# A change to a kernel

A Trainium2 kernel in raw Bass. Each change is traced through the code before it is run; then its result is given, and at the end why.

## The inputs

From the reference program:

~~~python
D_MODEL = 1024
BATCH = 1
SEQ = 2048
DEPTH = 1
DEC_BATCH = 8
DEC_SEQ = 4
PAST_LEN = 16384
PAGE_SIZE = 128
N_META = 16
D_MIX = D_MODEL
D_POOL = D_MIX // 2
D_REC = D_MIX - D_POOL
POOL_WINDOWS = (2, 4, 8, 16)
N_POOL_GROUPS = len(POOL_WINDOWS)
POOL_GROUP = D_POOL // N_POOL_GROUPS
POOL_BUF = max(POOL_WINDOWS) - 1
REC_HEAD_F = 128
N_REC_HEADS = D_REC // REC_HEAD_F
REC_HEAD_I = D_REC // N_REC_HEADS
REC_CHUNK = 64
D_FF = 2816
CONV_W = 3
D_IN = D_POOL + 4 * D_REC
EPS = 1e-6
kernel_name = 'hymba_pool_hgrn2_convffn_step'
_drawn_inputs = setup_inputs
def setup_inputs(seed: int = 0) -> dict:
    key = jax.random.key(seed)
    ks = jax.random.split(key, 21)
    nrm = lambda k, shape, s: jax.random.normal(k, shape, jnp.float32) * s
    return {
        'x_prompt': nrm(ks[0], (BATCH, SEQ, D_MODEL), 1.0),
        'x_sample': nrm(ks[1], (DEC_BATCH, DEC_SEQ, D_MODEL), 1.0),
        'state_pool': nrm(ks[2], (DEPTH, DEC_BATCH, POOL_BUF, D_POOL), 1.0),
        'state_rec': nrm(ks[3], (DEPTH, DEC_BATCH, N_REC_HEADS, REC_HEAD_F, REC_HEAD_I), 0.3),
        'state_conv': nrm(ks[4], (DEPTH, DEC_BATCH, CONV_W - 1, D_FF), 1.0),
        'meta_tokens': nrm(ks[5], (N_META, D_MODEL), 1.0),
        'norm1_g': 1.0 + nrm(ks[6], (DEPTH, D_MODEL), 0.02),
        'w_in': nrm(ks[7], (DEPTH, D_MODEL, D_IN), D_MODEL ** -0.5),
        'w_pool': nrm(ks[8], (DEPTH, N_POOL_GROUPS, POOL_GROUP, POOL_GROUP), POOL_GROUP ** -0.5),
        'pool_scale': 1.0 + nrm(ks[9], (DEPTH, D_POOL), 0.02),
        'lb_raw': nrm(ks[10], (DEPTH, D_REC), 0.1),
        'rec_norm_g': 1.0 + nrm(ks[11], (DEPTH, REC_HEAD_I), 0.02),
        'w_out': nrm(ks[12], (DEPTH, D_MIX, D_MODEL), D_MIX ** -0.5),
        'norm2_g': 1.0 + nrm(ks[13], (DEPTH, D_MODEL), 0.02),
        'w_a': nrm(ks[14], (DEPTH, D_MODEL, D_FF), D_MODEL ** -0.5),
        'w_b': nrm(ks[15], (DEPTH, D_MODEL, D_FF), D_MODEL ** -0.5),
        'conv_w': nrm(ks[16], (DEPTH, CONV_W, D_FF), CONV_W ** -0.5),
        'conv_b': nrm(ks[17], (DEPTH, D_FF), 0.01),
        'w_down': nrm(ks[18], (DEPTH, D_FF, D_MODEL), D_FF ** -0.5),
        'final_g': 1.0 + nrm(ks[19], (D_MODEL,), 0.02),
    }
def setup_inputs(seed=0):
    import zlib
    import numpy as np
    out = dict(_drawn_inputs(seed))
    spreads = {}
    factors = {'meta_tokens': 4.452,
     'pool_scale': 5.268,
     'rec_norm_g': 6.982,
     'norm2_g': 2.751,
     'conv_b': 8.0,
     'final_g': 2.843}
    for name, (base, spread) in spreads.items():
        noise = np.random.default_rng([zlib.crc32(name.encode()), seed]).standard_normal(out[name].shape)
        drawn = base * np.exp(spread * noise) if base else spread * noise
        out[name] = __import__('jax').numpy.asarray(drawn.astype(out[name].dtype))
    for name, factor in factors.items():
        out[name] = (out[name] * factor).astype(out[name].dtype)
    return out
~~~

## The kernel

This version passes the check below. Parts that the changes do not touch are left out, as marked.

~~~python
from contextlib import ExitStack, contextmanager
import numpy as np
import concourse.bass as bass
from concourse import mybir
F32 = mybir.dt.float32
F32R = mybir.dt.float32r
ALU = mybir.AluOpType
ACT = mybir.ActivationFunctionType
P = 128
D_MODEL = 1024
SEQ = 2048
DEC_BATCH = 8
# ... lines 13 to 22 left out
HEAD = N_META + SAMPLES
SEQS = 1 + DEC_BATCH
BLOCK = 512
BLOCKS = SEQ // BLOCK
TILES = BLOCK // P
WIDE = HEAD + BLOCK
CUT = HEAD + BLOCK // 2
FRONT, BACK = slice(0, CUT), slice(CUT, WIDE)
KD = D_MODEL // P
FT = D_FF // P
UNIT = 1024
# ... lines 34 to 39 stand in the diff
TOKEN_BANKS = ((0, 1), (2, 3), (4, 5), (6, 7))
FIRST_TOKEN_BANKS = ((2, 3), (1, 0), (5, 6), (7, 4))
FIRST_HALF_BANKS = (5, 6, 7, 4, 0)
CONV_OUT_BANKS = (3, 6, 7)
U_BEHIND = {0: 1, 2: 2, 4: 3}
POOLED_BEHIND = {0: 0, 1: 1, 3: 2, 10: 3}
GATE_BEHIND = ({5: 0, 7: 1, 8: 2, 10: 3}, {2: 1, 6: 2, 10: 3})
SILU_BEHIND = {10: 0, 11: 1, 12: 2, 13: 3}
# ... lines 48 to 54 left out
C_HMASK = C_RESET + WIDE
# ... lines 56 to 59 left out
def shape_tables():
# ... lines 61 to 68 left out
    reset = np.ones(WIDE, np.float32)
# ... lines 70 to 72 left out
    t[:, C_RESET:C_RESET + WIDE] = reset
# ... lines 74 to 85 left out
class Order:
    def __init__(self, engine, sem):
        self.engine, self.sem, self.base, self.n = engine, sem, 0, 0
    def mark(self, instruction):
        instruction.then_inc(self.sem, 1)
        self.n += 1
    def settle(self):
        self.engine.wait_ge(self.sem, self.base + self.n)
    @contextmanager
    def loop(self, lo, hi, marks):
        base, n = self.base, self.n
        with self.engine.Fori(lo, hi) as i:
            self.base, self.n = base + n + (i - lo) * marks, 0
            yield i
            assert self.n == marks, (self.n, marks)
        self.base, self.n = base, n + (hi - lo) * marks
def trunk_step(nc, x_prompt, x_sample, state_pool, state_rec, state_conv, meta_tokens, vectors, w_in, w_pool,
               w_out, w_a, w_b, w_down, final_g, tables,
               y_prompt, y_sample, pool_prompt, rec_prompt, conv_prompt, pool_sample, rec_sample, conv_sample):
    with ExitStack() as ctx:
        def sb(name, shape, dt=F32):
            return ctx.enter_context(nc.sbuf_tensor(name, shape, dt))
        def sem(name):
            return ctx.enter_context(nc.semaphore(name))
        h_hi = sb("h_hi", [P, KD, WIDE], F32R)
        h_lo = sb("h_lo", [P, KD, WIDE], F32R)
        x_tok = sb("x_tok", [P, TILES + 1, D_MODEL])
        with nc.sbuf_tensor("w_raw", [P, 4, 2, UNIT], F32) as w_raw:
            pass
        w_both = sb("w_both", [P, 4, 2, UNIT], F32R)
        w_lo = w_both[:, :, 0, :]
        w_hi = w_both[:, :, 1, :]
# ... lines 118 to 125 stand in the diff
        state = sb("state", [P, HEADS, P])
        conv_hist = sb("conv_hist", [P, FT, 2])
        u_hist = sb("u_hist", [P, HEADS, POOL_BUF])
        norms = sb("norms", [P, 4, TILES + 1])
        sumsq, var, rstd, rtmp = (norms[:, i, :] for i in range(4))
        osumsq = sb("osumsq", [P, TILES + 1, HEADS])
        ovar = sb("ovar", [P, (TILES + 1) * HEADS])
        orstd = sb("orstd", [P, (TILES + 1) * HEADS])
        ortmp = sb("ortmp", [P, (TILES + 1) * HEADS])
        lb = sb("lb", [P, 4, HEADS])
        f_rest = lb[:, 3, :]
        o_junk = sb("o_junk", [P, P])
        g_end = sb("g_end", [P, HEADS, TILES])
        arena = sb("arena", [P, 24956])
        ps = ctx.enter_context(nc.psum_tensor("ps", [P, 8, 512], F32))
        ident = tab[:, C_IDENT:C_IDENT + P]
        masks = tab[:, C_MASK:C_MASK + (1 + LEVELS) * P]
        reset = tab[:, C_RESET:C_RESET + WIDE]
# ... lines 144 to 161 left out
        q_t = part(0, HEADS, WIDE)
        k_t = part(2240, HEADS, WIDE)
        g_t = part(4480, HEADS, WIDE)
# ... lines 165 to 167 left out
        f_u = part(11840, 2, WIDE)
        f_low = part(12960, 2, WIDE)
        f_r = part(14080, 2, WIDE)
        f_one = part(19008, 2, WIDE)
        f_lb = part(20128, 2, WIDE)
        m_lv = [part(11840, LEVELS, BLOCK), part(15424, LEVELS, BLOCK)]
        dec = part(19008, 2, BLOCK)
        yg = part(11840, TILES, 512)
        hyg = part(13888, HEADS * HEAD)
        u_sum = part(23902, 2, POOL_BUF + BLOCK)
# ... lines 178 to 181 left out
        kd = part(21854, 2, BLOCK)
        qe = part(22878, 2, BLOCK)
# ... lines 184 to 197 left out
        acts = part(0, FT, WIDE)
# ... lines 199 to 248 left out
        x1_product, hx1_product, x1_ready, hx1_ready = (
            sem("x1_product"), sem("hx1_product"), sem("x1_ready"), sem("hx1_ready"))
# ... lines 251 to 258 left out
        act_hi_ready, act_lo_ready, act0_used = sem("act_hi_ready"), sem("act_lo_ready"), sem("act0_used")
# ... lines 260 to 266 left out
        def win(w):
            return slice(w * P, (w + 1) * P)
        def main(t):
            return slice(HEAD + P * t, HEAD + P * (t + 1))
# ... lines 271 to 285 left out
        def down_bank(n, t, hd):
            return ((0, 1, 2, 5, 4), (3, 6, 7, 0, 1))[n][t] if hd else 4 * (1 - n) + t
# ... lines 288 to 301 left out
        def exponent(engine, b, h, i):
# ... lines 303 to 308 left out
            if i == LEVELS:
                gw = g.rearrange("p (w t) -> p w t", t=P)
                engine.tensor_tensor(dec[:, i % 2, :].rearrange("p (w t) -> p w t", t=P),
                                gw[:, :, P - 1:P].broadcast_to([P, TILES, P]), gw, ALU.subtract).then_inc(dec_ready, 1)
            else:
                exponents(engine, dec[:, i % 2, :], g, 2 ** i, BLOCK).then_inc(dec_ready, 1)
        @block.sync
        def _(sp):
            def split(u):
                return w_split[u] if isinstance(u, int) else w_split[bass.ds(u, 1)].rearrange("a p n -> (a p) n")
            def keep(slot, u):
                sp.wait_ge(w_ready, u + 1)
                sp.dma_start(split(u), w_both[:, slot].rearrange("p a n -> p (a n)").bitcast(F32)).then_inc(split_stored[slot], 16)
            def unit(b, slot, u, fours, dst, src, kept=None):
                if not (isinstance(b, int) and isinstance(u, int) and u < 4):
                    sp.wait_ge(unit_done, b * UNITS + u - 3)
                    if isinstance(b, int):
                        sp.wait_ge(split_stored[slot], 16 * fours)
                    elif isinstance(u, int) and u < 4:
                        sp.wait_ge(split_stored[slot], 16 * (UNITS // 4))
                if not isinstance(b, int):
                    sp.dma_start(w_both[:, slot].rearrange("p a n -> p (a n)").bitcast(F32),
                                 split(u if kept is None else kept)).then_inc(w_loaded[slot], 16)
                    return
                sp.dma_start(dst, src).then_inc(w_loaded[slot], 16)
# ... lines 334 to 344 left out
            def body(b):
# ... lines 346 to 355 left out
                if not isinstance(b, int):
                    for t in range(TILES):
                        sp.wait_ge(y_stored[t], 16 * b)
                        sp.dma_start(x_tok[:, t, :], x_prompt[bass.ds(b * BLOCK + P * t, P), :]).then_inc(
# ... lines 360 to 372 left out
                for n in range(2):
                    cols = slice(n * 512, (n + 1) * 512)
                    for j in range(2):
# ... lines 376 to 378 left out
                        if (n, j) == (0, 1 if isinstance(b, int) else 0):
# ... lines 380 to 383 left out
                            for t in range(TILES):
                                sp.dma_start(x_next[:, t, :],
                                             x_prompt[bass.ds((b + 1) % BLOCKS * BLOCK + P * t, P), :]).then_inc(
# ... lines 387 to 392 left out
            def store_y(b):
                for t in range(TILES):
                    sp.wait_ge(out_ready, 4 * b + t + 1)
                    sp.dma_start(y_prompt[bass.ds(b * BLOCK + P * t, P), :], x_tok[:, t, :]).then_inc(y_stored[t], 16)
# ... lines 397 to 403 left out
            for t in range(TILES):
                sp.dma_start(x_tok[:, t, :], x_prompt[P * t:P * (t + 1), :]).then_inc(x_loaded[t], 16)
                if t == 0:
                    sp.dma_start(tab[:, 0:P], tables[:, 0:P]).then_inc(ident_loaded, 16)
                if t == 1:
                    sp.dma_start(x_tok[0:N_META, TILES, :], meta_tokens).then_inc(hx_loaded, 16)
                    sp.dma_start(x_tok[N_META:HEAD, TILES, :], x_sample).then_inc(hx_loaded, 16)
# ... lines 411 to 427 left out
        def _(pool):
            def units(j):
                for s in range(4):
                    pool.wait_ge(w_loaded[s], 16 * (j + 1))
                    nc.gpsimd.tensor_scalar(w_hi[:, s, :], w_raw[:, s, 0, :], 1.0, 1.0, ALU.mult, ALU.mult).then_inc(
                        w_hi_ready, 1)
                    pool.wait_ge(w_hi_ready, 4 * j + s + 1)
                    nc.gpsimd.tensor_tensor(w_lo[:, s, :], w_raw[:, s, 0, :], w_hi[:, s, :].bitcast(F32),
                                            ALU.subtract).then_inc(w_ready, 1)
# ... lines 437 to 450 left out
        def _(pe):
            def three(out, lhs, rhs, first, last):
                nc.tensor.matmul(out, lhs[0], rhs[0], start=first, stop=False)
                nc.tensor.matmul(out, lhs[1], rhs[0], start=False, stop=False)
                return nc.tensor.matmul(out, lhs[0], rhs[1], start=False, stop=last)
# ... lines 456 to 460 left out
            def wslot(s, k):
                return [w[:, s, :].rearrange("p (k n) -> p k n", k=k) for w in (w_hi, w_lo)]
            def features(s, out, cols):
                w = wslot(s, KD)
                for k in range(KD):
                    last = three(out, (w[0][:, k, :], w[1][:, k, :]), (h_hi[:, k, cols], h_lo[:, k, cols]),
                                 k == 0, k == KD - 1)
                return last
            def high_features(s, out, cols):
                w = wslot(s, KD)
                for k in range(KD):
                    nc.tensor.matmul(out, w[0][:, k, :], h_hi[:, k, cols], start=k == 0, stop=False)
                    nc.tensor.matmul(out, w[1][:, k, :], h_hi[:, k, cols], start=False, stop=False)
            def low_features(s, out, cols):
                w = wslot(s, KD)
                for k in range(KD):
                    last = nc.tensor.matmul(out, w[0][:, k, :], h_lo[:, k, cols], start=False, stop=k == KD - 1)
                return last
            MAIN = slice(HEAD, WIDE)
# ... lines 480 to 485 left out
            def rows_turned(t, half, to):
                    for k in range(4):
                        last = nc.tensor.transpose(
                            ps[:, to, k * P:(k + 1) * P],
# ... lines 490 to 497 left out
            def features_wide(s, front, back):
                w = wslot(s, KD)
                pieces = ((ps[:, front, 0:CUT], FRONT), (ps[:, back, HEAD:CUT], BACK))
                for k in range(KD):
                    for n, (lhs, rhs) in enumerate(((w[0], h_hi), (w[1], h_hi), (w[0], h_lo))):
                        for out, cols in pieces:
                            last = nc.tensor.matmul(out, lhs[:, k, :], rhs[:, k, cols], start=(k, n) == (0, 0),
                                                    stop=(k, n) == (KD - 1, 2))
                return last
            def feature_tile(b, u, banks):
                weights(b, u, u % 4, u // 4)
                if isinstance(banks, tuple):
                    last = features_wide(u % 4, *banks)
                else:
                    last = features(u % 4, ps[:, banks, :], MAIN)
                last.then_inc(unit_done, 1)
# ... lines 514 to 519 stand in the diff
                    w = wslot((u0 + i) % 4, 2)
                    for kk in range(2):
                        for t in range(TILES + hd):
                            cols = main(t) if t < TILES else slice(0, HEAD)
                            out = ps[:, banks[t], :] if t < TILES else ps[0:HEAD, hbank, :]
                            last = token_product(out, cols, 2 * i + kk, kk, w)
                    last.then_inc(unit_done, 1)
            def token_rows(b, hd, t):
                pe.wait_ge(xn_ready, 8 * b + 4 + t + 1)
                for half in range(2):
                    rows_turned(t, half, (FIRST_TOKEN_BANKS if hd else TOKEN_BANKS)[t][half])
            def out_by_token(b):
                def product(half, t, i, slot):
                    for kk in range(2):
                        last = token_product(ps[:, TOKEN_BANKS[t][half], :], main(t), 2 * i + kk, kk, wslot(slot, 2))
# ... lines 535 to 568 left out
            def y_transposes(b, hd):
                for t in range(TILES):
# ... lines 571 to 573 left out
                    for h in range(HEADS):
                        last = nc.tensor.transpose(ps[:, y_bank(t, hd), win(h)], o_tok[:, t, win(h)], ident)
# ... lines 576 to 589 left out
            def first_out_and_norm():
                def product(t, i):
                    out, cols = (ps[:, FIRST_HALF_BANKS[t], :], main(t)) if t < TILES else (
# ... lines 593 to 596 left out
                for i in range(4):
                    weights(0, U_OUT + 4 + i, i, U_OUT // 4 + 1)
                    order = ((TILES, hx1_product), (0, x1_product), (1, x1_product))
                    for t, done in order if i else order[1:] + order[:1]:
                        if not i and t == TILES:
                            pe.wait_ge(x1_ready, 2)
# ... lines 603 to 605 left out
                for i in range(4):
# ... lines 607 to 611 left out
                    if i == 2:
                        pe.wait_ge(x1_ready, 4)
# ... lines 614 to 618 left out
            def attention(b, hd):
# ... lines 620 to 638 left out
                def kd_transposed(i):
# ... lines 640 to 647 left out
                    nc.tensor.transpose(ps[:, 5, 0:P], kd[:, h % 2, win(w)], ident).then_inc(kdt_done, 1)
                def outputs(i):
# ... lines 650 to 660 left out
                    nc.tensor.matmul(o, qe[:, h % 2, win(w)], state[:, h, :], start=False, stop=True).then_inc(o_done, 1)
# ... lines 662 to 818 left out
            def up(b, hd):
                def first_pair():
# ... lines 821 to 829 left out
                    for m in range(4):
                        features(m, ps[:, 2 * (m % 2) + m // 2, BLOCK // 2:BLOCK], slice(HEAD + BLOCK // 2, WIDE)).then_inc(
# ... lines 832 to 890 left out
            def conv_out_half(half):
# ... lines 892 to 895 left out
                    pe.wait_ge(act_ready, FT)
                for f in range(11 * half, 11 * half + 11):
                    last = nc.tensor.transpose(ps[0:16, CONV_OUT_BANKS[f % 11 // 4], win(f % 11 % 4)], conv_out[:, f, :], ident)
                last.then_inc(conv_out_t, 1)
            def down(b, hd):
                for n in range(2):
                    def ktile(i, kk, slot, wk, first, fin):
                        d = 2 * FT * b + FT * n + 2 * i + kk
                        pe.wait_ge(act_lo_ready, d + 1)
# ... lines 905 to 914 stand in the diff
                        ktile(i, 0, slot, 0, first, False).then_inc(act0_used, 1)
                        ktile(i, 1, slot, 1, False, False).then_inc(unit_done, 1)
                    if n and hd:
                        pe.wait_ge(conv_out_taken, 2)
                    if not n and hd:
                        pe.wait_ge(a_taken, FT)
                        pe.wait_ge(act_ready, FT - 1)
                        pe.wait_ge(hb_taken, FT - 1)
                    pair(0, 0, True)
# ... lines 924 to 937 left out
                    for kk in range(2):
                        weights(b, U_DOWN + 12 * n + 10 + kk, 2 + kk, U_DOWN // 4 + 3 * n + 2)
                        ktile(10, kk, 2 + kk, kk, False, kk == 1).then_inc(unit_done, 1)
# ... lines 941 to 978 left out
        def _(act):
# ... lines 980 to 988 left out
            def root_guess(v, out, ready, value, signal):
                act.wait_ge(ready, value)
# ... lines 991 to 1024 left out
            def head_recurrence(take_u):
                take_u(0)
                for h in range(HEADS):
# ... lines 1028 to 1030 left out
                    nc.scalar.copy(kd_tok[0:HEAD, 0, :], ps[0:HEAD, 5, 0:P]).then_inc(hkdt_ready, 1)
# ... lines 1032 to 1038 left out
                    nc.scalar.copy(o_feat, ps[:, 4, 0:HEAD]).then_inc(hof_ready, 1)
                    act.wait_ge(ho_done, h + 1)
                    nc.scalar.copy(o_tok[0:HEAD, TILES, win(h)], ps[0:HEAD, 4, 0:P]).then_inc(ho_taken, 1)
# ... lines 1042 to 1044 left out
                    nc.scalar.activation(o_junk[0:HEAD, :], o_tok[0:HEAD, TILES, win(h)], ACT.Square,
                                         accum_out=osumsq[0:HEAD, TILES, h:h + 1]).then_inc(ho_squared, 1)
# ... lines 1047 to 1049 left out
            def body(b, hd):
                lo = 0 if hd else HEAD
# ... lines 1052 to 1063 left out
                for h in range(HEADS):
# ... lines 1065 to 1069 left out
                    else:
                        nc.scalar.activation(q_t[:, h, HEAD:WIDE], ps[:, h, :], ACT.Silu).then_inc(q_taken, 1)
# ... lines 1072 to 1080 left out
                for t in range(TILES):
                    nc.scalar.copy(v_tok[:, t, :], ps[:, v_bank(t, hd), :]).then_inc(v_taken, 1)
                if hd:
                    head_decays(0)
                def take_gate(g):
                    act.wait_ge(unit_done, UNITS * b + U_GATE + g + 1)
                    act.wait_ge(eg_ready, 4 * b + g + 1)
                    if hd:
                        nc.scalar.copy(gate_t[:, g, FRONT], ps[:, 6, 0:CUT])
                        nc.scalar.copy(gate_t[:, g, BACK], ps[:, 7, HEAD:CUT]).then_inc(gate_taken, 1)
                    else:
                        nc.scalar.copy(gate_t[:, g, HEAD:WIDE], ps[:, 6 + g % 2, :]).then_inc(gate_taken, 1)
                def silu(g):
                    act.wait_ge(gate_taken, 4 * b + g + 1)
                    nc.scalar.activation(gate_t[:, g, lo:WIDE], gate_t[:, g, lo:WIDE], ACT.Silu).then_inc(gate_ready, 1)
                def take_u(g):
# ... lines 1097 to 1107 left out
                    else:
                        nc.scalar.copy(u_ext(hd)[:, POOL_BUF:POOL_BUF + BLOCK], ps[:, u_bank(g), :]).then_inc(u_taken, 1)
# ... lines 1110 to 1126 left out
                if hd:
                    take_gate(0)
                    act.wait_ge(u_rows_t, 1)
                    nc.scalar.copy(pool_rows[0:SAMPLES, :], ps[0:SAMPLES, 3, :]).then_inc(u_rows_ready, 1)
# ... lines 1131 to 1134 left out
                def kd_tokens(i):
# ... lines 1136 to 1139 left out
                    nc.scalar.copy(kd_tok[:, i % 2, :], ps[:, 5, 0:P]).then_inc(kdt_ready, 1)
                kd_tokens(0)
                for i in range(HEADS * TILES):
# ... lines 1143 to 1146 left out
                    nc.scalar.copy(o_tok[:, w, win(h)], ps[:, 4, 0:P]).then_inc(o_taken, 1)
# ... lines 1148 to 1150 left out
                    nc.scalar.activation(o_junk[:, :], o_tok[:, w, win(h)], ACT.Square,
                                         accum_out=osumsq[:, w, h:h + 1]).then_inc(o_squared, 1)
# ... lines 1153 to 1173 left out
                for t in range(TILES):
                    act.wait_ge(yg_ready, 4 * b + t + 1)
                    nc.scalar.copy(h_hi[:, 4:8, main(t)], yg[:, t, :].rearrange("p (k n) -> p k n", k=4)).then_inc(
# ... lines 1177 to 1186 left out
                def tile_square(t):
                    act.wait_ge(x1_ready, 4 + t + 1 if hd else 8 * b + 2 * (t + 1))
# ... lines 1189 to 1203 left out
                def up_take(j, r, early, ready, value):
# ... lines 1205 to 1207 left out
                    act.wait_ge(ready, value)
# ... lines 1209 to 1216 left out
                def head_take(j, r, early, bias, w2):
# ... lines 1218 to 1224 left out
                    own.mark(nc.scalar.copy(hae[:, 0, 2:2 + N_META], ps[:, front, 0:N_META]))
                    own.mark(nc.scalar.copy(hae[:, 1:SEQS, 2:2 + DEC_SEQ],
                                            ps[:, front, N_META:HEAD].rearrange("p (n t) -> p n t", t=DEC_SEQ)))
                    for piece, cols in up_main(early, r, 0):
                        nc.scalar.copy(like(a_ext[:, r, 2 + cols.start:2 + cols.stop], piece), piece)
                    own.settle()
                    nc.scalar.activation(hcv, hae[:, :, 2:2 + N_META], ACT.Identity, bias=bias, scale=w2).then_inc(
                        ha_taken, 1)
                    for piece, cols in up_main(early, r, 0):
                        last = nc.scalar.activation(like(conv[:, r, cols], piece), piece, ACT.Identity, bias=bias, scale=w2)
# ... lines 1235 to 1241 left out
                def up_tile(j, r, first):
                    up_take(j, r, first, unit_done, UNITS * b + U_UP + 4 * j + 2 * r + 1)
# ... lines 1244 to 1258 left out
                def conv_out_rows(half):
                    act.wait_ge(conv_out_t, half + 1)
                    for i in range(3):
                        m = (4, 4, 3)[i] * P
                        at = (11 * half + 4 * i) * P
                        last = nc.scalar.copy(conv_rows[0:16, at:at + m], ps[0:16, CONV_OUT_BANKS[i], 0:m])
                    last.then_inc(conv_out_taken, 1)
                def split(n, i, kk, first):
                    u = UNITS * b + U_DOWN + 12 * n
                    if not first:
                        if kk == 0:
                            act.wait_ge(act0_used, 20 * b + 10 * n + i)
                        else:
                            act.wait_ge(unit_done, u + i)
                    elif n:
                        act.wait_ge(unit_done, u - 1 + kk)
                    elif kk == 0:
# ... lines 1276 to 1285 stand in the diff
                up_tiles()
                if not hd:
                    pair(0, 0, True)
                if hd:
                    pair(0, 1)
                    for half in range(2):
                        pair(0, 2 + half)
                        conv_out_rows(half)
# ... lines 1294 to 1318 left out
                for t in range(TILES):
                    act.wait_ge(x2_ready, 8 * b + 4 + t + 1)
                    square(x_tok, t, 12 * b + 12 + t)
# ... lines 1322 to 1325 left out
                if hd:
                    act.wait_ge(hout_ready, 1)
                    act.dma_start(y_sample, x_tok[N_META:HEAD, TILES, :]).then_inc(hout_ready, 16)
            def scaled(t):
                nc.scalar.activation(xn[:, t % 2, :], x_tok[:, t, :], ACT.Copy, scale=rstd[:, t:t + 1]).then_inc(xn_ready, 1)
            nc.scalar.preload_act_table_set("natural_log_exp_and_others")
            act.wait_ge(sums_cleared, 2)
            for t in range(2):
                act.wait_ge(x_loaded[t], 16)
                square(x_tok, t, t)
# ... lines 1336 to 1344 left out
            nc.scalar.activation(xn[0:HEAD, 0, :], x_tok[0:HEAD, TILES, :], ACT.Copy,
# ... lines 1346 to 1367 left out
            nc.scalar.copy(last_rows[0:POOL_BUF, :], ps[0:POOL_BUF, 0, :]).then_inc(last_taken, 1)
# ... lines 1369 to 1378 left out
        def _(dve):
            own = Order(dve, dve_order)
            v = nc.vector
            def root(x, y, t, mean, ready, guess, gvalue, src, told=False):
                own.settle()
                v.tensor_scalar(x, src, mean, EPS, ALU.mult, ALU.add).then_inc(ready, 1)
# ... lines 1385 to 1402 left out
            def rows(n, w, x, t, bank0, ahead=True):
# ... lines 1404 to 1414 left out
                for half in range(2):
                    dve.wait_ge(h_hi_ready, 2 * (n + t) + half + 1)
                    v.tensor_tensor(h_lo[:, 4 * half:4 * half + 4, main(t)],
                                    t32[:, half, :].rearrange("p (k n) -> p k n", k=4),
                                    h_hi[:, 4 * half:4 * half + 4, main(t)].bitcast(F32),
                                    ALU.subtract).then_inc(h_ready, 1)
# ... lines 1421 to 1427 left out
            def first_low(n, t):
                for half in range(2):
                    dve.wait_ge(h_hi_ready, 2 * (n + t) + half + 1)
                    v.tensor_tensor(h_lo[:, 4 * half:4 * half + 4, main(t)],
                                    t32_first[t][:, half, :].rearrange("p (k n) -> p k n", k=4),
                                    h_hi[:, 4 * half:4 * half + 4, main(t)].bitcast(F32),
                                    ALU.subtract).then_inc(h_ready, 1)
# ... lines 1435 to 1442 left out
            def head_low(w):
                th = t32_head.rearrange("p (k n) -> p k n", k=KD)
                dve.wait_ge(hh_hi_ready, (1, 3)[w])
                v.tensor_tensor(h_lo[:, :, 0:HEAD], th, h_hi[:, :, 0:HEAD].bitcast(F32), ALU.subtract).then_inc(hh_ready, 1)
# ... lines 1447 to 1477 left out
            def residual_and_norm(b, hd):
# ... lines 1479 to 1481 left out
                if hd:
                    half_residual(0, 1, 0, U_OUT + 4, x1_ready, hx1_ready)
                    dve.wait_ge(hx1_product, 1)
                    v.tensor_tensor(x_tok[0:HEAD, TILES, c], x_tok[0:HEAD, TILES, c], ps[0:HEAD, FIRST_HALF_BANKS[TILES], :],
                                    ALU.add).then_inc(hx1_ready, 1)
# ... lines 1487 to 1494 left out
                def add(t):
                    if hd:
                        v.tensor_tensor(x_tok[:, t, c], x_tok[:, t, c], ps[:, FIRST_HALF_BANKS[t], :], ALU.add).then_inc(
                            x1_ready, 1)
                    else:
                        x = x_tok[:, t, :].rearrange("p (n c) -> p n c", n=2)
                        v.tensor_tensor(x, x, ps[:, 2 * t:2 * t + 2, :], ALU.add).then_inc(x1_ready, 2)
# ... lines 1502 to 1538 left out
            def forget_gates(b, hd):
                lo = 0 if hd else HEAD
# ... lines 1541 to 1549 left out
                def cumulate(h):
# ... lines 1551 to 1557 left out
                    v.tensor_tensor_scan(g_t[:, h, c], reset[:, c], low, 0.0, ALU.mult, ALU.add).then_inc(g_ready, 1)
# ... lines 1559 to 1597 left out
            def pool_group(b, hd, g, between=None):
# ... lines 1599 to 1633 left out
                v.scalar_tensor_tensor(out=pooled[:, g, HEAD:WIDE], in0=s[:, POOL_BUF:POOL_BUF + BLOCK],
                                       scalar=1.0 / w, in1=ue[:, POOL_BUF:POOL_BUF + BLOCK], op0=ALU.mult,
                                       op1=ALU.subtract).then_inc(pooled_ready, 1)
# ... lines 1637 to 1679 left out
            def head_attention():
                dve.wait_ge(v_taken, 4)
                for h in range(HEADS):
# ... lines 1683 to 1695 left out
                    v.tensor_reduce(ha_t[0:HEAD, :], ha_all[0:HEAD, :].rearrange("p (l t) -> p t l", t=HEAD),
                                    mybir.AxisListType.X, ALU.add).then_inc(hat_ready, 1)
# ... lines 1698 to 1723 left out
            def operand(b, h, i):
# ... lines 1725 to 1729 left out
                if i < LEVELS:
                    level_operand(m_lv[h % 2][:, i, :], dec[:, i % 2, :], k, q, 2 ** i, BLOCK).then_inc(lv_ready, 1)
# ... lines 1732 to 1743 left out
            def attention(b, hd):
                def masked(i):
# ... lines 1746 to 1752 left out
                    if hd:
                        if n:
                            dve.wait_ge(o_done, n)
                        v.tensor_tensor(a_sum, a_all[:, 0:4 * P], a_all[:, 4 * P:8 * P], ALU.add).then_inc(at_ready, 1)
# ... lines 1757 to 1760 left out
                    v.tensor_tensor(a_two[:, i % 2, :], a_all[:, 0:2 * P], a_all[:, 2 * P:4 * P], ALU.add).then_inc(
                        at_ready, 1)
                masked(0)
                for i in range(HEADS * TILES):
# ... lines 1765 to 1770 left out
                    v.scalar_tensor_tensor(out=state[:, h, :], in0=state[:, h, :], scalar=g_end[:, h, w:w + 1],
                                           in1=ps[:, 5, P:2 * P], op0=ALU.mult, op1=ALU.add).then_inc(s_ready, 1)
# ... lines 1773 to 1780 left out
            def mixer_output(b, hd):
# ... lines 1782 to 1785 left out
                root(ovar[:, :], orstd[:, :], ortmp[:, :], 1.0 / P, ovar_ready, oguess_ready, b + 1,
                     osumsq[:, :, :].rearrange("p t h -> p (t h)"))
                for t in (list(range(TILES)) if not hd else [TILES] + list(range(TILES))):
                    rows = slice(0, P) if t < TILES else slice(0, HEAD)
                    for h in range(HEADS):
                        ot = o_tok[rows, t, win(h)]
                        last = v.tensor_scalar(ot, ot, orstd[rows, 4 * t + h:4 * t + h + 1], None, ALU.mult)
# ... lines 1793 to 1795 left out
                def gated(t):
                    dve.wait_ge(yt_done, 4 * b + t + 1)
                    v.scalar_tensor_tensor(out=yg[:, t, :].rearrange("p (k n) -> p k n", k=4),
                                           in0=ps[:, y_bank(t, hd), :].rearrange("p (k n) -> p k n", k=4), scalar=gcol,
                                           in1=gate_t[:, :, main(t)], op0=ALU.mult, op1=ALU.mult).then_inc(yg_ready, 1)
                gated(0)
                for t in range(TILES):
# ... lines 1803 to 1805 left out
                    v.tensor_tensor(h_lo[:, 4:8, main(t)], yg[:, t, :].rearrange("p (k n) -> p k n", k=4),
                                    h_hi[:, 4:8, main(t)].bitcast(F32), ALU.subtract).then_inc(y_taken, 1)
                if hd:
# ... lines 1809 to 1813 left out
                    v.tensor_tensor(h_lo[:, 4:8, 0:HEAD], hy, h_hi[:, 4:8, 0:HEAD].bitcast(F32), ALU.subtract).then_inc(
                        hh_ready, 1)
            def half_residual(b, hd, n, unit, ready, hready):
                c = slice(n * 512, (n + 1) * 512)
                if ready is x1_ready and n == 0:
                    for t in range(TILES):
                        dve.wait_ge(x_loaded[t], 16 * (b + 1))
                dve.wait_ge(unit_done, UNITS * b + unit)
                def to(t):
                    return bank(n, t) if ready is x1_ready else down_bank(n, t, hd)
# ... lines 1824 to 1831 stand in the diff
                    dve.wait_ge(conv_in_t, 1)
                    own.mark(v.tensor_copy(conv_in[:, :, :], ps[:, 7, 0:FT * 16].rearrange("p (f n) -> p f n", f=FT)))
                    own.settle()
                def tile(j, r, first, last=False):
                    ft = 2 * j + r
                    n = FT * b + ft
                    w0 = vec[:, bass.ds(V_CONV_W + ft, 1)]
                    w1 = vec[:, bass.ds(V_CONV_W + FT + ft, 1)]
                    if hd:
                        hae = ha_ext[:, r, :].rearrange("p (n t) -> p n t", n=SEQS)
                        hcv = hconv[:, r, :].rearrange("p (n t) -> p n t", n=SEQS)
                        v.tensor_copy(hae[:, 1:SEQS, 0:2],
                                      conv_in[:, bass.ds(ft, 1), :].rearrange("p a (n r) -> p (a n) r", r=2)).then_inc(
# ... lines 1845 to 1847 left out
                        own.mark(v.tensor_copy(conv_hist[:, bass.ds(ft, 1), :], hae[:, 0:1, N_META:N_META + 2]))
                        v.tensor_copy(conv_out[:, bass.ds(ft, 1), :].rearrange("p a (n r) -> p (a n) r", r=2),
                                      hae[:, 1:SEQS, DEC_SEQ:DEC_SEQ + 2])
                        own.mark(v.scalar_tensor_tensor(out=hcv, in0=hae[:, :, 1:1 + N_META], scalar=w1, in1=hcv,
                                                        op0=ALU.mult, op1=ALU.add))
                        own.settle()
                        v.scalar_tensor_tensor(out=hcv, in0=hae[:, :, 0:N_META], scalar=w0, in1=hcv,
                                               op0=ALU.mult, op1=ALU.add).then_inc(hconv_ready, 1)
                    ae, cv = a_ext[:, r, :], conv[:, r, :]
                    own.mark(v.tensor_copy(ae[:, 0:2], conv_hist[:, bass.ds(ft, 1), :].rearrange("p a b -> p (a b)")))
                    own.settle()
                    dve.wait_ge(a_taken, n + 1)
                    own.mark(v.scalar_tensor_tensor(out=cv, in0=ae[:, 1:1 + BLOCK], scalar=w1, in1=cv, op0=ALU.mult,
                                                    op1=ALU.add))
                    own.settle()
                    v.scalar_tensor_tensor(out=cv, in0=ae[:, 0:BLOCK], scalar=w0, in1=cv, op0=ALU.mult,
                                           op1=ALU.add).then_inc(conv_ready, 1)
                    v.tensor_copy(conv_hist[:, bass.ds(ft, 1), :].rearrange("p a b -> p (a b)"),
                                  ae[:, BLOCK:BLOCK + 2])
# ... lines 1867 to 1869 left out
                    if hd:
                        front = up_banks(first, r, 1)[0]
                        dve.wait_ge(hgelu_ready, n + 1)
                        v.tensor_tensor(acts[:, bass.ds(ft, 1), 0:N_META], hcv[:, 0:1, :],
                                        ps[:, front:front + 1, 0:N_META], ALU.mult)
                        v.tensor_tensor(
                            acts[:, bass.ds(ft, 1), N_META:HEAD].rearrange("p a (n t) -> p (a n) t", t=DEC_SEQ),
# ... lines 1877 to 1880 left out
                    for piece, cols in up_main(first, r, 1) if hd else [(ps[:, 2 + r, :], slice(0, BLOCK))]:
                        end = v.tensor_tensor(
                            like(acts[:, bass.ds(ft, 1), HEAD + cols.start:HEAD + cols.stop].rearrange("p a b -> p (a b)"),
                                 piece), like(gelu[:, r, cols], piece), piece, ALU.mult)
                    end.then_inc(act_ready, 1)
                for r in range(2):
                    tile(0, r, True)
                with own.loop(1, FT // 2 - 1, 2 * (4 if hd else 2)) as j:
                    for r in range(2):
                        tile(j, r, False)
# ... lines 1891 to 1904 stand in the diff
                    pair(0, i)
                dve.wait_ge(squared, 12 * b + 12)
                own.settle()
                v.tensor_scalar(var[:, :], sumsq[:, :], 1.0 / D_MODEL, EPS, ALU.mult, ALU.add).then_inc(var_ready, 1)
                pair(1, 0)
                half_residual(b, hd, 0, U_DOWN + 12, x2_ready, hx2_ready)
                root_step(var[:, :], rstd[:, :], rtmp[:, :], guess_ready, 2 * b + 2)
                pair(1, 1)
                scaled(first, x_next, 0)
                scaled(first, x_next, 1)
                for i in range(2, NEXT_AT + 1):
                    pair(1, i)
                for t in range(TILES):
                    pair(1, NEXT_AT + 1 + t)
                    rows(first, 0, x_next, t, next_rows_banks(t, hd))
# ... lines 1920 to 1922 left out
            def final_norm(b, hd):
# ... lines 1924 to 1929 left out
                for t in range(TILES):
                    v.scalar_tensor_tensor(out=x_tok[:, t, :], in0=x_tok[:, t, :], scalar=rstd[:, t:t + 1],
                                           in1=fg, op0=ALU.mult, op1=ALU.mult).then_inc(out_ready, 1)
                if hd:
                    x = x_tok[0:HEAD, TILES, :]
# ... lines 1935 to 1955 left out
            v.memset(osumsq[:, :, :], 1.0).then_inc(sums_cleared, 1)
            dve.wait_ge(sums_cleared, 2)
            dve.wait_ge(setup_t, 1)
            own.mark(v.tensor_copy(vec[:, :], ps[:, 7, 0:V_END]))
            own.settle()
            raw = vec[:, V_LB:V_LB + HEADS]
            own.mark(v.tensor_copy(lb[:, 3, :], raw))
            own.settle()
            v.tensor_tensor(lb[:, 0, :], raw, lb[:, 3, :], ALU.subtract).then_inc(vec_ready, 1)
# ... lines 1965 to 1995 left out
~~~

## The check

Each version is built for the chip and then run in the instruction-level simulator with its race detector on. The run must end, and the outputs must be finite and agree with the reference within bounds. A version can fail by a data race, a semaphore race, a deadlock, NaN or inf, wrong values, a read of memory that it has not written, or a refusal by the build. The simulator fills memory that was never written with NaN and refuses most reads of bytes that still belong to an earlier tile.

## Change 1, to the kernel above

~~~diff
--- before.py
+++ after.py
@@ -34,6 +34,7 @@
 UNITS = 96
 U_F, U_Q, U_V, U_U, U_GATE, U_OUT, U_UP, U_DOWN = 0, 4, 8, 12, 16, 20, 28, 72
 LEVELS = 7
+HEAD_SLOT = 64
 HEAD_LEVELS = 4
 EXT = POOL_BUF + N_META
 NEXT_AT = 3
@@ -118,8 +119,10 @@
         w_split = nc.dram_tensor("w_split", [UNITS, P, 2 * UNIT], F32, kind="Internal").ap()
         with nc.sbuf_tensor("pooled", [P, HEADS, WIDE], F32) as pooled:
             pass
-        act_hi = sb("act_hi", [P, 2, WIDE], F32R)
-        act_lo = sb("act_lo", [P, 2, WIDE], F32R)
+        act_both = sb("act_both", [P, 2, BLOCK + HEAD_SLOT + WIDE], F32R)
+        act_hi, act_hi_head, act_lo = (act_both[:, :, 0:BLOCK], act_both[:, :, BLOCK:BLOCK + HEAD],
+                                       act_both[:, :, BLOCK + HEAD_SLOT:])
+        act_head = act_both[:, :, BLOCK:BLOCK + HEAD_SLOT + HEAD]
         tab = sb("tab", [P, C_END])
         vec = sb("vec", [P, V_END])
         wp = sb("wp", [P, HEADS, P])
@@ -514,6 +517,9 @@
             def token_product(out, cols, k, kk, w):
                 return three(out, (h_hi[:, k, cols], h_lo[:, k, cols]), (w[0][:, kk, :], w[1][:, kk, :]),
                              k == 0, k == KD - 1)
+            def head_product(out, both, w, first, last):
+                nc.tensor.matmul(out, both, w[0], start=first, stop=False)
+                return nc.tensor.matmul(out, both, w[1], start=False, stop=last)
             def token_tiles(b, u0, banks, hbank, hd, units=range(4)):
                 for i in units:
                     weights(b, u0 + i, (u0 + i) % 4, (u0 + i) // 4)
@@ -905,10 +911,13 @@
                         for t in range(TILES + hd):
                             if n and hd and first and t == 3:
                                 pe.wait_ge(x2_ready, 8 * b + 2)
-                            cols = main(t) if t < TILES else slice(0, HEAD)
-                            out = ps[:, down_bank(n, t, hd), :] if t < TILES else ps[0:HEAD, down_bank(n, t, hd), :]
-                            last = three(out, (act_hi[:, kk, cols], act_lo[:, kk, cols]),
-                                         [w[:, slot, wk * 512:(wk + 1) * 512] for w in (w_hi, w_lo)], first, fin)
+                            rows = [w[:, slot, wk * 512:(wk + 1) * 512] for w in (w_hi, w_lo)]
+                            if t == TILES:
+                                last = head_product(ps[0:HEAD_SLOT + HEAD, down_bank(n, t, hd), :], act_head[:, kk, :], rows,
+                                                    first, fin)
+                            else:
+                                last = three(ps[:, down_bank(n, t, hd), :], (act_hi[:, kk, win(t)], act_lo[:, kk, main(t)]),
+                                             rows, first, fin)
                         return last
                     def pair(i, slot, first):
                         weights(b, U_DOWN + 12 * n + i, slot, U_DOWN // 4 + 3 * n + i // 4)
@@ -1276,10 +1285,10 @@
                         act.wait_ge(act_ready, FT * b + 20)
                         if hd:
                             act.wait_ge(hb_taken, 20)
-                    lo = 0 if hd else HEAD
-                    nc.scalar.copy(act_hi[:, kk, lo:WIDE],
-                                   acts[:, bass.ds(2 * i + kk, 1), lo:WIDE].rearrange("p a b -> p (a b)")).then_inc(
-                                       act_hi_ready, 1)
+                    tile = acts[:, bass.ds(2 * i + kk, 1), :].rearrange("p a b -> p (a b)")
+                    if hd:
+                        nc.scalar.copy(act_hi_head[:, kk, :], tile[:, 0:HEAD])
+                    nc.scalar.copy(act_hi[:, kk, :], tile[:, HEAD:WIDE]).then_inc(act_hi_ready, 1)
                 def pair(n, i, first=False):
                     for kk in range(2):
                         split(n, i, kk, first)
@@ -1824,8 +1833,13 @@
                 for t in range(TILES):
                     v.tensor_tensor(x_tok[:, t, c], x_tok[:, t, c], ps[:, to(t), :], ALU.add).then_inc(ready, 1)
                     if hd and t == 0:
-                        v.tensor_tensor(x_tok[0:HEAD, TILES, c], x_tok[0:HEAD, TILES, c],
-                                        ps[0:HEAD, to(TILES), :], ALU.add).then_inc(hready, 1)
+                        x = x_tok[0:HEAD, TILES, c]
+                        if ready is x1_ready:
+                            v.tensor_tensor(x, x, ps[0:HEAD, to(TILES), :], ALU.add).then_inc(hready, 1)
+                            continue
+                        own.mark(v.tensor_tensor(x, x, ps[0:HEAD, to(TILES), :], ALU.add))
+                        own.settle()
+                        v.tensor_tensor(x, x, ps[HEAD_SLOT:HEAD_SLOT + HEAD, to(TILES), :], ALU.add).then_inc(hready, 1)
             def up(b, hd):
                 if hd:
                     own.mark(v.memset(ha_ext[:, :, :], 0.0))
@@ -1891,14 +1905,20 @@
                 tile(FT // 2 - 1, 0, False)
                 tile(FT // 2 - 1, 1, False, True)
             def down_low(b, hd, n, i):
-                lo = 0 if hd else HEAD
                 for kk in range(2):
                     dve.wait_ge(act_hi_ready, 2 * FT * b + FT * n + 2 * i + kk + 1)
-                    v.tensor_tensor(act_lo[:, kk, lo:WIDE],
-                                    acts[:, bass.ds(2 * i + kk, 1), lo:WIDE].rearrange("p a b -> p (a b)"),
-                                    act_hi[:, kk, lo:WIDE].bitcast(F32), ALU.subtract).then_inc(act_lo_ready, 1)
+                    tile = acts[:, bass.ds(2 * i + kk, 1), :].rearrange("p a b -> p (a b)")
+                    if hd:
+                        v.tensor_tensor(act_lo[:, kk, 0:HEAD], tile[:, 0:HEAD], act_hi_head[:, kk, :].bitcast(F32),
+                                        ALU.subtract)
+                    v.tensor_tensor(act_lo[:, kk, HEAD:WIDE], tile[:, HEAD:WIDE], act_hi[:, kk, :].bitcast(F32),
+                                    ALU.subtract).then_inc(act_lo_ready, 1)
             def down(b, hd):
                 first = 8 * b + 8
+                if hd:
+                    for kk in range(2):
+                        v.tensor_scalar(act_both[:, kk, BLOCK + HEAD:BLOCK + HEAD_SLOT].rearrange("p (a b) -> p a b", a=4),
+                                        osumsq[:, 0:4, :], 0.0, None, ALU.mult)
                 def pair(n, i):
                     down_low(b, hd, n, i)
                 with dve.Fori(1, FT // 2) as i:
~~~

### Trace

1. The hunks in order:
 - Constant `HEAD_SLOT = 64`.
 - `act_hi` and `act_lo` become one tensor `act_both` [P, 2, 1136]. `act_hi` is columns 0:512, `act_hi_head` 512:560, a gap 560:576, and `act_lo` 576:1136. `act_head` is 512:624, 112 columns wide.
 - New `head_product`: two matmuls with `act_head` as the stationary operand.
 - `ktile`: the head goes to `ps[0:112, bank]`, and the main tiles use `win(t)` for hi and `main(t)` for lo.
 - ACT `split`: two copies, with `act_hi_ready` on the last.
 - `half_residual`: the x2 head is added from rows 0:48 and then rows 64:112, with an `own` mark and settle between.
 - DVE `down_low`: two subtracts, with `act_lo_ready` on the last.
 - DVE `down`: when `hd`, zeroes gap columns 560:576 for kk = 0 and 1 from `osumsq * 0.0`.

2. Sizes. HEAD is N_META + SAMPLES = 16 + 32 = 48, and WIDE = 48 + 512 = 560. `act_lo` starts at 512 + 64 = 576 and ends at 1136, which is 560 columns. `act_head` has 64 + 48 = 112 columns: 48 hi, 16 gap, 48 lo. The growth is 2 * 16 * 4 = 128 bytes per partition. The total cannot be formed from the printed lines.

3. Arithmetic of the head. Row r < 48 of the bank gets hi·w_hi + hi·w_lo, and row 64 + r gets lo·w_hi + lo·w_lo. Their sum is the old three products plus the tiny lo·lo term. Rows 48:64 take the gap columns and nobody reads them. The stationary operand has 112 columns, at most 128, and the output is 512 fp32, one bank. `start=first` on the first matmul clears the bits on all four quadrants of that bank, and rows 0:112 form one group. The values are right.

4. Main tiles. `act_hi[:, kk, win(t)]` for t = 0 is 0:128 of the main columns, and `act_lo[:, kk, main(0)]` is 48:176, the same tokens. For t = 3 they are 384:512 and 432:560. They match.

5. ACT `split`. When `hd`, the first copy has no increment and the second has one. Does the wait on `act_hi_ready` cover the first? The Trainium skill's PSUM page says that the ScalarE and VectorE queues are strict FIFO; the two copies are neighbours on one queue and the later one signals. The passing code uses the same form for `gate_t` FRONT and BACK, which shows how the check treats it. `down_low` has the same shape, with the increment on its later subtract. The count stays one per kk, so `2 * FT * b + FT * n + 2 * i + kk + 1` still matches.

6. `half_residual`. The first head add is marked and settled before the second reads x. Each operand has 48 rows; x starts at partition 0 and the PSUM input at 64, and the single PSUM input respects the limit of one. `hready` still rises once. In the x1 case `continue` ends only that trip, after both adds. With `hd` this is outside any `own.loop`, so its mark-count assert is untouched.

7. Gap write, operands. The output 560:576 as [P, 4, 4] matches `osumsq[:, 0:4, :]`, [P, 4, 4]. `osumsq` was memset to 1.0 and later holds sums of squares, so times 0.0 it gives 0. DVE already read it in `mixer_output`, so its writers are done.

8. Gap write, order. Who reads those bytes first? PE, in `ktile(0, 0, slot, 0, True, False)` at t = TILES: `head_product(..., act_head[:, kk, :], ...)` reads 512:624, gap included. Its gate is `pe.wait_ge(act_lo_ready, d + 1)` with d = 0, so value 1. Extra waits for n = 0 and `hd` are `a_taken` FT, `act_ready` FT - 1 = 21 and `hb_taken` 21.

9. Where does `act_lo_ready` reach 1? DVE `down` as printed goes from the gap writes straight to `dve.Fori(1, FT // 2)` with `pair(0, i)`, starting at i = 1. So `down_low(b, hd, 0, 0)` runs somewhere before `down`. The line calling it is left out (perhaps behind `tile(..., last)`), but the waits fix its place independently:
 - DVE `pair(0, 1)` kk = 0 waits `act_hi_ready` >= 3.
 - ACT's third split (n = 0, i = 1, kk = 0, not first) waits `act0_used` >= 1.
 - `act0_used` is incremented by PE `ktile(0, 0, ...)`, whose last instruction is the head product.
 - That ktile needs `act_lo_ready` >= 1.
 So the increments to 1 and 2 must come before the loop, hence before the gap writes in DVE order.

10. Does any other signal follow the gap writes and reach PE before ktile 0? The two `tensor_scalar` calls carry no `then_inc` or `own.mark`. The next DVE increment after them is `act_lo_ready` to 3, and it cannot happen until ktile 0 has finished. `act_ready` 21 and even 22 come from `up`, before the gap writes. So no edge can order the gap write of kk = 0 before PE's first read of it, nor does any edge hold the write until after the read. PE `ktile(i=0, kk=1)` waits `act_lo_ready` 2, also already given: the kk = 1 gap has the same state.

11. Can the timing or the contents hide it? Twelve matmuls for t = 0..3 precede the head product, so the zeroing may land first in time. A race detector judges by ordering, and the access patterns do overlap on 560:576. The contents before zeroing: `pooled`, four rows of 560, was freed and probably shares these addresses, so the gap may hold stale finite numbers. They would only reach unread rows 48:64, so the values would not show the fault.

12. Later trips. ktile with i = 1, kk = 0 waits `act_lo_ready` 3, which DVE raises after the gap writes, so that read is ordered. n = 1 and the last pair likewise. For b > 0, `hd` is false and neither side touches the gap.

13. Weighing. Layout, arithmetic, counts and operand rules close. The gap zeroing is placed in `down`, after the first pair's low parts have been signalled, and PE's first two head products read the gap with only those older signals. This lack of order holds on every schedule. The forecast is a data race between the DVE write of `act_both[:, kk, 560:576]` and the PE read through `act_head` in the first block. A report of an unwritten read is the less likely form.

Verdict before the run: it fails with a data race (chance of passing: 7 in 100).

### Result

The version failed with a data race.

~~~text
RaceCondition: Single-core race (core 0)
WRITE(act_both) without proper synchronization with prior op READ(act_both) which is PE instruction #3713, but this WRITE is only synchronized with PE instructions through #3699.
Prior Instruction I-3858 :  PE Matmult out=[dt.float32@ps_set+2048:[[4096, 112], [1, 512]]] in=[dt.float32r@w_both_set:[[8192, 128], [1, 512]], dt.float32r@act_both_set+512:[[2272, 128], [1, 112]]] start_tensor_calc=False stop_tensor_calc=False tile_size=(128, 128) tile_position=(0, 0)  update:S[act0_used]++1
Current Instruction I-10143 : DVE TensorScalarPtr out=[dt.float32r@act_both_set+560:[[2272, 128], [1, 16]]] in=[dt.float32@osumsq_set:[[20, 128], [1, 16]], 0] op0=AluOpType.mult reverse0=False op1=AluOpType.bypass reverse1=False apply_transpose=False is_tensor_scalar_addr=False is_scalar_tensor_tensor=False is_tensor_tensor_scan=False negate_second_output=False 
~~~

## Trying a fix

Step 10 found this. `#3713` (I-3858) raises `act0_used` and reads from `act_both+512` into bank 4 (`ps+2048`): the kk = 0 head product. The DVE write at `+560`, ordered only after PE `#3699`, is its gap. Zeroing must precede `down_low(b, hd, 0, 0)`; `up` opens with a settle.

~~~diff
--- before.py
+++ after.py
@@ -1844,4 +1844,8 @@
                 if hd:
                     own.mark(v.memset(ha_ext[:, :, :], 0.0))
+                    for kk in range(2):
+                        own.mark(v.tensor_scalar(
+                            act_both[:, kk, BLOCK + HEAD:BLOCK + HEAD_SLOT].rearrange("p (a b) -> p a b", a=4),
+                            osumsq[:, 0:4, :], 0.0, None, ALU.mult))
                     dve.wait_ge(conv_in_t, 1)
                     own.mark(v.tensor_copy(conv_in[:, :, :], ps[:, 7, 0:FT * 16].rearrange("p (f n) -> p f n", f=FT)))
@@ -1916,8 +1920,4 @@
             def down(b, hd):
                 first = 8 * b + 8
-                if hd:
-                    for kk in range(2):
-                        v.tensor_scalar(act_both[:, kk, BLOCK + HEAD:BLOCK + HEAD_SLOT].rearrange("p (a b) -> p a b", a=4),
-                                        osumsq[:, 0:4, :], 0.0, None, ALU.mult)
                 def pair(n, i):
                     down_low(b, hd, n, i)
~~~

Both gap writes now finish at the settle before any tile of `up`, so `act_lo_ready` 1 and 2 carry them to PE. The two marks lie outside `own.loop`. `act_both` likely reuses the bytes of `pooled`, but its PE reads feed the output products that DVE awaited in the residual. Size is unchanged. The main risk is a second fault in unprinted uses of bank 4 or in `half_residual`. Chance of passing: 84 in 100.

The patched version passed the check.

The pass confirms that the gap writes now reach PE ahead of its first head product (not run on a chip). It is a cure: the settle that already stood in `up` now covers both marks, and nothing of the change is given up. "Zeroing must precede `down_low(b, hd, 0, 0)`" is too strong: a semaphore raised by both writes in `down` and awaited by PE would also order them. That `pooled` shares the bytes was a guess.

## Why change 1 failed

The rule is the race detector's, seen in the message: a write and a read of the same bytes on two engines need a wait between them, one way or the other. Before the change `act_hi` and `act_lo` had no gap. The columns of them that PE read were filled by the copy and subtract of the same `kk`, ahead of `act_lo_ready`, so that one count covered the whole operand.

On a chip the order is missing too, but the code feeds the gap columns only into PSUM rows 48:64, while `half_residual` adds rows 0:48 and 64:112. The outputs would not change (not run).

The trace in hindsight. The forecast was right. Steps 8 to 10 decided it, and they hold. The result confirms the missing edge for kk = 0; the kk = 1 pair is not named, and the patched version moved both writes together. Step 9 worked around the unprinted call of the first `down_low` by means of the waits, and the repair agrees. Step 11 guessed that `pooled` shares the addresses; nothing printed settles that.

To carry over. When a change adds padding that is filled once and read through a wider operand, check that the fill precedes an increment on which the first reader waits, including a first trip peeled out ahead of the loop. Bytes whose results nobody uses still need that order to pass the race detector.
